# A change to a kernel

A Trainium2 kernel in raw Bass. Each change is traced through the code before it is run; then its result is given, and at the end why.

## The inputs

From the reference program:

~~~python
D_MODEL = 1024
BATCH = 1
SEQ = 512
DEPTH = 2
HEAD_DIM = 64
N_HEADS = 16
D_MIX = N_HEADS * HEAD_DIM
N_HEADS_A = 8
N_KV_A = 2
WINDOW = 128
N_HEADS_B = 4
MOBA_BLOCK = 256
MOBA_TOPK = 3
N_HEADS_C = 4
C_KV_LATENT = 128
N_IDX_HEADS = 4
IDX_DIM = 64
DSA_TOPK = 256
D_FF = 2816
N_BUCKETS = 32
MAX_DISTANCE = 128
RMS_EPS = 1e-6
Q_BLOCK = 128
A_Q = N_HEADS_A * HEAD_DIM
A_KV = N_KV_A * HEAD_DIM
B_QKV = N_HEADS_B * HEAD_DIM
C_Q = N_HEADS_C * HEAD_DIM
C_QIDX = N_IDX_HEADS * IDX_DIM
COL_SIZES = (A_Q, A_KV, A_KV, B_QKV, B_QKV, B_QKV, C_Q, C_KV_LATENT, C_QIDX, IDX_DIM, N_IDX_HEADS)
D_IN = A_Q + 2 * A_KV + 3 * B_QKV + C_Q + C_KV_LATENT + C_QIDX + IDX_DIM + N_IDX_HEADS
GRID_W = 64
CTX_LEN = 256
A_HEADS = 8
A_KV_HEADS = 2
A_WINDOW = 128
A_BLOCK = 128
B_HEADS = 8
NA_ROWS = 8
NA_COLS = 16
QA_W = A_HEADS * HEAD_DIM
KVA_W = A_KV_HEADS * HEAD_DIM
QKVB_W = B_HEADS * HEAD_DIM
EVEN_IN = QA_W + 2 * KVA_W + 3 * QKVB_W
EVEN_OUT = (A_HEADS + B_HEADS) * HEAD_DIM
def setup_inputs(seed=0):
    out = dict(first_inputs(seed))
    for name, value in second_inputs(seed + 1).items():
        if name != "x":
            out[name + "_2"] = value
    return out
def setup_inputs(seed=0):
    import zlib
    import numpy as np
    out = dict(_drawn_inputs(seed))
    spreads = {}
    factors = {'attn_sinks': 8.0,
     'kv_norm_c': 4.72,
     'norm_mix_2': 6.447,
     'a_q_norm_2': 8.0,
     'a_k_norm_2': 8.0,
     'a_sink_2': 8.0,
     'b_q_norm_2': 8.0,
     'b_k_norm_2': 8.0,
     'b_rpb_2': 8.0,
     'o_qa_norm_2': 8.0,
     'o_kva_norm_2': 6.425,
     'o_qn_nope_2': 8.0,
     'o_qn_rope_2': 8.0,
     'o_kn_nope_2': 8.0,
     'o_kn_rope_2': 8.0}
    for name, (base, spread) in spreads.items():
        noise = np.random.default_rng([zlib.crc32(name.encode()), seed]).standard_normal(out[name].shape)
        drawn = base * np.exp(spread * noise) if base else spread * noise
        out[name] = jnp.asarray(drawn.astype(out[name].dtype))
    for name, factor in factors.items():
        out[name] = (out[name] * factor).astype(out[name].dtype)
    return out
~~~

## The kernel

This version passes the check below. Parts that the changes do not touch are left out, as marked.

~~~python
from contextlib import ExitStack
import numpy as np
import concourse.bass as bass
from concourse import mybir
F32 = mybir.dt.float32
F32R = mybir.dt.float32r
ACT = mybir.ActivationFunctionType
ALU = mybir.AluOpType
AX = mybir.AxisListType.X
D = 1024
KC = D // 128
T = 512
CT = 256
NQ = T // 128
HD = 64
DEPTH = 2
# ... lines 17 to 24 left out
N_IN1 = -(-W_IN_COLS // 128)
LAYER1_TILES = 2 * CH1 * 6 + N_IN1 + 8
EVEN_COLS = 2304
N_INE = EVEN_COLS // 128
# ... lines 29 to 35 stand in the diff
    uid = [0]
    def name(base):
        uid[0] += 1
        return f"{base}_{uid[0]}"
    def sb(ctx, base, shape, dt=F32):
        return ctx.enter_context(nc.sbuf_tensor(name(base), shape, dt))
    with top:
        ps = top.enter_context(nc.psum_tensor("ps", [128, 8, 512], F32))
        X = sb(top, "x", [128, KC, T])
        ident = sb(top, "ident", [128, 128])
        ones = sb(top, "ones", [128, 128])
        head_ones = sb(top, "head_ones", [128, 128])
        eps = sb(top, "eps", [128, 1])
# ... lines 49 to 60 left out
        class Sems:
            def __init__(self):
                self.ctx = ExitStack()
                self.all = []
# ... lines 65 to 68 left out
            def clear(self):
                nums = sorted(s.num for s in self.all)
                at = 0
                while at < len(nums):
# ... lines 73 to 75 left out
                    nc.sync.sem_clear(range(nums[at], nums[end] + 1))
                    at = end + 1
# ... lines 78 to 81 left out
        def vec(key, n=KC, at=0):
            a = io["vec_at"][key] + at
            return vecs[:, a:a + n]
        class Stream:
            def __init__(self, ctx, S, tiles, n_raw, n_hl, total=None):
                self.tiles, self.n_raw, self.n_hl = tiles, n_raw, n_hl
                self.total = total or tiles.shape[0]
                self.raw = sb(ctx, "w_raw", [128, n_raw, 1024])
                self.hi = sb(ctx, "w_hi", [128, n_hl, 1024], F32R)
                self.lo = sb(ctx, "w_lo", [128, n_hl, 1024], F32R)
                self.landed = [S("w_landed") for _ in range(n_raw)]
                self.hi_done, self.lo_done, self.used = S("w_hi_done"), S("w_lo_done"), S("w_used")
            def load(self, sp, base=0):
                R = self.n_raw
                rounds, rest = divmod(self.total, R)
                def fetch(r, n):
                    at = base + n
# ... lines 99 to 111 left out
            def split_hi(self, act, n, i=0, step=0):
                if n >= self.total:
                    return
                R, H = self.n_raw, self.n_hl
                act.wait_ge(self.landed[n % R], 16 * (n // R + 1) + i * (16 * step // R))
                if n >= H:
                    act.wait_ge(self.used, n - H + 1 + i * step)
                act.activation(self.hi[:, n % H, :], self.raw[:, n % R, :], ACT.Copy).then_inc(self.hi_done, 1)
            def split_lo(self, dve, n, i=0, step=0):
                if n >= self.total:
                    return
                dve.wait_ge(self.hi_done, n + 1 + i * step)
                dve.tensor_tensor(self.lo[:, n % self.n_hl, :], self.raw[:, n % self.n_raw, :],
                                  self.hi[:, n % self.n_hl, :].bitcast(F32), ALU.subtract
                                  ).then_inc(self.lo_done, 1)
# ... lines 127 to 129 left out
            def ready(self, pe, n, i=0, step=0):
                pe.wait_ge(self.lo_done, n + 1 + i * step)
# ... lines 132 to 134 left out
            def at(self, n, a, b):
                s = n % self.n_hl
                return self.hi[:, s, a:b], self.lo[:, s, a:b]
        def mm3(pe, out, lhs, rhs, start, stop):
            pe.matmul(out, lhs[0], rhs[0], start=start, stop=False)
            pe.matmul(out, lhs[0], rhs[1], start=False, stop=False)
            return pe.matmul(out, lhs[1], rhs[0], start=False, stop=stop)
        class Norm:
            def __init__(self, S, tmp, src, n, gain, shift, out, bank=7, nk=KC):
                self.src, self.n, self.gain, self.shift, self.out, self.bank = src, n, gain, shift, out, bank
                self.nk, self.tmp = nk, tmp
                self.sq_done, self.sum_done, self.root_done, self.inv_done = S("sq"), S("sum"), S("root"), S("inv")
                self.scaled, self.hi_done, self.lo_done = S("scaled"), S("norm_hi"), S("norm_lo")
            def acc(self):
                return ps[:, self.bank, 0:self.n]
            def scalar(self, act, src_ready=None):
                sq, root, h = self.tmp["sq"], self.tmp["root"], self.tmp["h"]
# ... lines 152 to 171 left out
            def tensor(self, pe):
                for c in range(self.nk):
                    pe.wait_ge(self.sq_done, c + 1)
                    pe.matmul(self.acc(), ones[:, :], self.tmp["sq"][:, c % 2, 0:self.n], start=(c == 0),
                              stop=(c == self.nk - 1)).then_inc(self.sum_done, 1)
            def vector(self, dve):
                inv, h = self.tmp["inv"], self.tmp["h"]
                def scale(c):
                    dve.scalar_tensor_tensor(out=h[:, c % 3, 0:self.n], in0=self.src(c), scalar=self.gain(c),
                                             in1=inv[:, 0:self.n], op0=ALU.mult, op1=ALU.mult
                                             ).then_inc(self.scaled, 1)
# ... lines 183 to 201 left out
            def __init__(self, ctx, S, st, first, streams, swiglu, gains, buffers=None, beside=None):
                self.st, self.n0, self.streams, self.swiglu, self.gains = st, first, streams, swiglu, gains
                self.beside = beside
                self.up = 4 if swiglu else 2
                self.per = self.up + 2
                self.chunks = CH1 if swiglu else CH2
                if buffers:
                    self.mid, self.val, self.hi, self.lo = buffers.mid, buffers.val, buffers.hi, buffers.lo
                else:
                    self.mid = [sb(ctx, "mid", [128, 2, s["n"]]) for s in streams]
                    self.val = [sb(ctx, "val", [128, 2, s["n"]]) for s in streams]
                    self.hi = [sb(ctx, "a_hi", [128, 4, s["n"]], F32R) for s in streams]
                    self.lo = [sb(ctx, "a_lo", [128, 4, s["n"]], F32R) for s in streams]
                self.mid_done, self.val_done = S("mid"), S("val")
                self.hi_done, self.lo_done = S("a_hi"), S("a_lo")
                self.down_done, self.x_done = S("down"), S("x_done")
# ... lines 218 to 359 left out
            def __init__(self, S, st, first, streams, gains):
                self.st, self.n0, self.streams, self.gains = st, first, streams, gains
                self.x_done = S("proj_x")
            def tensor(self, pe, o_ready):
                o_ready(pe)
                for g in range(2):
                    for p in range(4):
                        n = self.n0 + 4 * g + p
                        self.st.ready(pe, n)
                        if g == 1 and p == 0 and len(self.streams) > 1:
                            pe.wait_ge(self.x_done, 4)
                        for s, stream in enumerate(self.streams):
                            for q in range(4):
                                for f in range(2):
                                    m = mm3(pe, ps[:, self.bank(g, q, s), 0:stream["n"]],
                                            self.st.at(n, f * 512 + q * 128, f * 512 + q * 128 + 128),
                                            (stream["h"][0][:, 2 * p + f, :], stream["h"][1][:, 2 * p + f, :]),
                                            p == 0 and f == 0, p == 3 and f == 1)
                        m.then_inc(self.st.used, 1)
            def bank(self, g, q, s):
                return q + 4 * (g if len(self.streams) == 1 else s)
            def scalar(self, act):
                for n in range(8):
                    self.st.split_hi(act, self.n0 + n + self.st.n_hl)
# ... lines 384 to 455 left out
                def turn(g):
                    pe.wait_ge(self.out_done, g + 1)
                    for c in range(0, len(self.turns[g]), 4):
                        if turns_done[0] >= 2:
                            pe.wait_ge(self.chunk_lo, turns_done[0] - 1)
                        for j in range(4):
                            m = pe.transpose(ps[:, 4 + turns_done[0] % 2, 128 * j:128 * j + 128],
                                             self.turns[g][c + j][0], ident[:, :])
                        m.then_inc(self.chunk_turned, 1)
                        turns_done[0] += 1
# ... lines 466 to 631 left out
                    "inv": sb(ctx, "inv8", [128, 16]), "den": sb(ctx, "den", [128, 8]),
                    "arg": sb(ctx, "arg", [128, 8]), "es": sb(ctx, "es", [128, 8]), "part": sb(ctx, "part", [128, 2])}
        class HeadTiles:
            def __init__(self, S, work, st, items, rot=None, cos=None, sin=None):
                self.items, self.st, self.w, self.rot, self.cos, self.sin = items, st, work, rot, cos, sin
                self.projected, self.sq_done, self.raw_done, self.sum_done = S("proj"), S("hsq"), S("raw"), S("hsum")
                self.root_done, self.inv_done, self.t_done = S("hroot"), S("hinv"), S("ht")
                self.rotated, self.cos_done, self.sin_done, self.out_done = S("rot"), S("cos"), S("sin"), S("hout")
                self.norms = [sum(not x["plain"] for x in items[:k]) for k in range(len(items) + 1)]
                self.parts = [sum(not x["tiles"] for x in items[:k]) for k in range(len(items) + 1)]
                self.ropes = [sum(x["rope"] for x in items[:k]) for k in range(len(items) + 1)]
            def bank(self, i, a, b):
                return ps[:, 2 * (i % 2):2 * (i % 2) + 2, :].rearrange("p a n -> p (a n)")[:, a:b]
            @staticmethod
            def halves(n):
                return [(0, min(n, 512))] + ([(512, n)] if n > 512 else [])
            def tensor(self, pe):
                items, w = self.items, self.w
                for i in range(len(items) + 2):
# ... lines 651 to 653 left out
                        items[i]["project"](pe, i, self.st.used if items[i]["tiles"] else self.projected)
                    if 1 <= i <= len(items) and not items[i - 1]["plain"]:
                        k, it = i - 1, items[i - 1]
# ... lines 657 to 670 left out
            def scalar(self, act):
                items, w = self.items, self.w
                for i in range(len(items) + 1):
                    if i < len(items):
                        it = items[i]
                        for n in it["tiles"]:
                            self.st.split_hi(act, n + self.st.n_hl)
                        if it["tiles"]:
                            act.wait_ge(self.st.used, it["tiles"][-1] + 1)
# ... lines 680 to 693 left out
                    if i >= 1 and not items[i - 1]["plain"]:
                        k, it = i - 1, items[i - 1]
                        act.wait_ge(self.sum_done, self.norms[k] + 1)
                        if self.norms[k]:
                            act.wait_ge(self.inv_done, self.norms[k])
                        act.activation(w["root"][:, 0:it["n"]],
                                       ps[:, 4:6, :].rearrange("p a n -> p (a n)")[:, 0:it["n"]], ACT.Ln,
                                       bias=eps[:, 0:1], scale=it["scale"]).then_inc(self.root_done, 1)
                        act.wait_ge(self.root_done, self.norms[k] + 1)
                        if self.norms[k]:
                            act.wait_ge(self.t_done, self.norms[k])
                        act.activation(w["inv"][:, 0:it["n"]], w["root"][:, 0:it["n"]], ACT.Exp, scale=-0.5
                                       ).then_inc(self.inv_done, 1)
            def vector(self, dve):
                items, w = self.items, self.w
                for i in range(len(items) + 2):
                    if i < len(items):
                        for n in items[i]["tiles"]:
                            self.st.split_lo(dve, n + self.st.n_hl)
                    if 1 <= i <= len(items) and not items[i - 1]["plain"]:
                        k, it = i - 1, items[i - 1]
                        n = it["n"]
                        dve.wait_ge(self.inv_done, self.norms[k] + 1)
                        dve.wait_ge(self.raw_done, k + 1)
                        if it["rope"]:
                            if k >= 1 and self.ropes[k - 1]:
                                dve.wait_ge(self.out_done, self.ropes[k - 1])
                            dve.scalar_tensor_tensor(out=w["t"][:, self.norms[k] % 2, 0:n], in0=w["raw"][:, self.norms[k] % 2, 0:n],
                                                     scalar=it["gain"], in1=w["inv"][:, 0:n], op0=ALU.mult,
                                                     op1=ALU.mult).then_inc(self.t_done, 1)
                        else:
                            for r, dst in it["dst"]:
                                m = dve.scalar_tensor_tensor(out=dst(0, n), in0=w["raw"][r, self.norms[k] % 2, 0:n],
                                                             scalar=it["gain"][r, :], in1=w["inv"][r, 0:n],
                                                             op0=ALU.mult, op1=ALU.mult)
                            m.then_inc(self.t_done, 1)
                    if 2 <= i and items[i - 2]["rope"]:
                        k, it = i - 2, items[i - 2]
                        t = w["t"][:, self.norms[k] % 2, :]
                        if self.ropes[k]:
                            dve.wait_ge(self.out_done, self.ropes[k])
                        dve.wait_ge(self.t_done, self.norms[k] + 1)
                        dve.tensor_tensor(w["cos"][:, :], t[:, 0:512], self.cos, ALU.mult).then_inc(self.cos_done, 1)
                        dve.wait_ge(self.rotated, self.ropes[k] + 1)
                        dve.tensor_tensor(w["sin"][:, :], ps[:, 6, 0:512], self.sin, ALU.mult
                                          ).then_inc(self.sin_done, 1)
                        dve.wait_ge(self.cos_done, self.ropes[k] + 1)
                        dve.wait_ge(self.sin_done, self.ropes[k] + 1)
                        for r, dst in it["dst"]:
                            m = dve.tensor_tensor(dst(0, 512), w["cos"][r, :], w["sin"][r, :], ALU.add)
                            if it["n"] > 512:
                                m = dve.tensor_copy(dst(512, it["n"]), w["t"][r, self.norms[k] % 2, 512:it["n"]])
                        m.then_inc(self.out_done, 1)
            def all_out(self, eng):
                eng.wait_ge(self.raw_done, len(self.items))
                if self.norms[-1]:
# ... lines 750 to 755 stand in the diff
                tab = sb(ctx, "bias_table", [33, 16])
                hot = sb(ctx, "bucket_lines", [33, 2, 640])
                line = sb(ctx, "line", [8, 2, 640])
                cond = sb(ctx, "cond", [2, D])
# ... lines 760 to 762 left out
                with nc.Block(no_gpsimd_drain=True) as block:
                    @block.sync
                    def _(sp):
                        for dst, src in ((ident, "ident"), (ones, "ones"), (head_ones, "head_ones"), (vecs, "vecs"),
                                         (tab, "bias_table"), (hot, "bucket_lines"), (cond, "cond")):
                            sp.dma_start(dst[:], io[src]).then_inc(small, 16)
# ... lines 769 to 791 left out
                    def _(dve):
                        dve.memset(eps[:], EPS).then_inc(const, 1)
# ... lines 794 to 799 left out
        def conditioning(CX):
            S = Sems()
            with ExitStack() as ctx:
                ctx_in, summed = S("ctx_in"), S("summed")
                sq, root, inv = sb(ctx, "sq", [128, 2, T]), sb(ctx, "root", [128, T]), sb(ctx, "inv", [128, T])
                sq_done, sum_done, root_done, inv_done = S("sq"), S("sum"), S("root"), S("inv")
                with nc.Block(no_gpsimd_drain=True) as block:
# ... lines 807 to 828 left out
                    def _(dve):
# ... lines 830 to 833 left out
                        for layer in range(DEPTH):
                            for half, key, at in ((0, "norm_mix", 8), (1, "norm_mlp", 32)):
                                gain = vec(f"{key}{layer}").rearrange("p (k s) -> p k s", s=1).broadcast_to([128, KC, 2])
# ... lines 837 to 844 left out
        def first_block():
            with ExitStack() as ctx:
# ... lines 847 to 861 left out
                work = sb(ctx, "topk", [128, 1152])
# ... lines 863 to 1126 left out
                        def ready(eng):
                            eng.wait_ge(evac, N_EVAC)
                            eng.wait_ge(kv_out, 2)
                            eng.wait_ge(relu_done, 12)
# ... lines 1131 to 1256 left out
        def gate(layer, half):
            return lambda s, o: mod[:, layer, 24 * half + 16 + o, s:s + 1]
        def even_layer(CX):
            S = Sems()
            N2 = T + CT
            with ExitStack() as ctx:
                Hh, Hl = sb(ctx, "h_hi", [128, KC, T], F32R), sb(ctx, "h_lo", [128, KC, T], F32R)
                Ch, Cl = sb(ctx, "c_hi", [128, KC, CT], F32R), sb(ctx, "c_lo", [128, KC, CT], F32R)
# ... lines 1265 to 1270 left out
                cos, sin = sb(ctx, "cos", [128, T]), sb(ctx, "sin", [128, T])
                rot = sb(ctx, "rot", [128, 128])
# ... lines 1273 to 1276 left out
                def carve(at, shape):
                    n = int(np.prod(shape))
                    v = arena[:, at:at + n]
                    return v if len(shape) == 1 else v.rearrange("p (a n) -> p a n", a=shape[0])
# ... lines 1281 to 1315 left out
                    n = items[i]["tiles"][0]
# ... lines 1317 to 1329 left out
                    return {"project": feature_tile, "n": N2, "plain": False, "ones": head_ones[:, :],
                            "scale": 1.0 / HD, "gain": gain, "rope": rope, "dst": dst, "tiles": [i]}
                def value_item(i, dst):
                    return {"project": token_tile, "n": N2, "plain": True, "rope": False, "tiles": [i],
                            "copies": lambda k: [(dst, ps[:, 2 * (k % 2):2 * (k % 2) + 2, :]
                                                  .rearrange("p a n -> p (a n)")[:, 0:N2]
                                                  .rearrange("p (q n) -> p q n", n=128), 1.0)]}
# ... lines 1337 to 1353 left out
                                  "tiles": [14 + 2 * c, 15 + 2 * c], "copies": copies})
# ... lines 1355 to 1388 left out
                groups = [{"out": O[:, g % 2, :].rearrange("p (a b d) -> p a b d", a=1, d=64), "shape": (1, 8),
# ... lines 1390 to 1398 left out
                proj = Project(S, st, N_INE, xs, gate(0, 0))
                near_in = near_staged
                with nc.Block() as block:
# ... lines 1402 to 1433 left out
                    def _(dve):
# ... lines 1435 to 1445 left out
                        def staged_bias(eng, u):
                            if u in staged:
                                k = staged[u][0]
                                eng.wait_ge(near_in[k % 2], 16 * (k // 2 + 1))
# ... lines 1450 to 1452 left out
        def mlp_layer(layer, CX):
            S = Sems()
            with ExitStack() as ctx:
                xs = [{"n": T, "x": X}] + ([{"n": CT, "x": CX}] if layer < DEPTH - 1 else [])
# ... lines 1457 to 1464 left out
                for s, stream in enumerate(xs):
                    gain, shift = modulation(layer, 1, s)
# ... lines 1467 to 1469 left out
                with nc.Block(no_gpsimd_drain=True) as block:
# ... lines 1471 to 1474 left out
                    def _(pe):
                        for s, norm in enumerate(norms):
                            if s:
                                pe.wait_ge(norms[s - 1].root_done, 1)
                            norm.tensor(pe)
                        mlp.tensor(pe, lambda eng, s, c: eng.wait_ge(norms[s].lo_done, c + 1))
# ... lines 1481 to 1487 left out
                    def _(dve):
                        st.start(st.split_lo, dve)
                        for norm in norms:
                            norm.vector(dve)
                        mlp.vector(dve)
                S.close()
        def odd_layer(CX):
            S = Sems()
# ... lines 1496 to 1502 stand in the diff
                V = sb(ctx, "v", [128, 6, 512])
                arena = sb(ctx, "arena", [128, 6 * N2 + 512])
                cos, sin = sb(ctx, "cos", [128, T]), sb(ctx, "sin", [128, T])
                rot, mla_ones = sb(ctx, "rot", [128, 128]), sb(ctx, "mla_ones", [128, 128])
                zeros = sb(ctx, "zeros", [128, 512])
                gq = sb(ctx, "q_gain", [128, 1])
# ... lines 1509 to 1511 left out
                def carve(at, shape):
                    n = int(np.prod(shape))
                    v = arena[:, at:at + n]
                    return v if len(shape) == 1 else v.rearrange("p (a n) -> p a n", a=shape[0])
# ... lines 1516 to 1524 stand in the diff
                norms = []
                for s, stream in enumerate(xs):
                    gain, shift = modulation(1, 0, s)
                    norms.append(Norm(S, nt, lambda c, x=stream["x"]: x[:, c, :], stream["n"], gain, shift,
                                      lambda part, c, h=stream["h"]: h[part][:, c, :], bank=7))
                raw_q = [V[:, :, :].rearrange("p a n -> p (a n)")[:, 512 * c:512 * c + 512] for c in range(3)]
                raw_k = [V[:, :, :].rearrange("p a n -> p (a n)")[:, 1536 + N2 * c:1536 + N2 * c + N2] for c in range(2)]
                norms.append(Norm(S, nt, lambda c: raw_q[c], T, lambda c: vec("qa_norm", 1, c), None,
                                  lambda part, c: (Qh, Ql)[part][:, c, :], bank=6, nk=3))
                norms.append(Norm(S, nt, lambda c: raw_k[c][:, 0:T], T, lambda c: vec("kva_norm", 1, c), None,
                                  lambda part, c: (Lh, Ll)[part][:, c, 0:T], bank=7, nk=2))
                norms.append(Norm(S, nt, lambda c: raw_k[c][:, T:N2], CT, lambda c: vec("kva_norm", 1, c), None,
# ... lines 1537 to 1539 left out
                def project_x(pe, i, bank, streams):
                    st.ready(pe, i)
                    for s, stream in enumerate(streams):
                        for k in range(KC):
                            if i == 0 or (i == 3 and s == 1):
                                pe.wait_ge(norms[s].lo_done, k + 1)
                            hh, hl = stream["h"]
                            m = mm3(pe, ps[:, bank + s, 0:stream["n"]], st.at(i, 128 * k, 128 * k + 128),
                                    (hh[:, k, :], hl[:, k, :]), k == 0, k == KC - 1)
# ... lines 1549 to 1604 stand in the diff
                             for qb in range(NQ) for h in range(8)]
                    groups = [{"out": O[:, g % 2, :].rearrange("p (a b d) -> p a b d", a=1, d=64), "shape": (1, 8),
                               "minus_sinks": None, "free_after": g - 1 if g >= 2 else None} for g in range(NQ)]
                    turns = {g: [(O[:, g % 2, 128 * c:128 * c + 128],
# ... lines 1609 to 1615 stand in the diff
                        for dst, src in ((cos, "mla_cos"), (sin, "mla_sin"), (rot, "mla_rotation"),
                                         (mla_ones, "mla_ones")):
                            sp.dma_start(dst[:], io[src]).then_inc(small, 16)
                        st.load(sp)
                    @block.tensor
                    def _(pe):
                        norms[0].tensor(pe)
                        pe.wait_ge(norms[0].root_done, 1)
                        norms[1].tensor(pe)
                        for i, (_, ns) in enumerate(latents):
                            if i >= 2:
                                pe.wait_ge(lat_done, i - 1)
                            project_x(pe, i, 2 * (i % 2), xs[:ns]).then_inc(st.used, 1)
# ... lines 1629 to 1631 left out
                        for half in range(2):
# ... lines 1633 to 1635 left out
                            else:
                                pe.wait_ge(atts[0].exped, 32)
                                pe.wait_ge(atts[0].chunk_lo, atts[0].turn_total)
                                pe.wait_ge(atts[0].out_done, NQ)
                            heads[half].tensor(pe)
                            atts[half].tensor(pe, heads[half].all_out)
                        proj.tensor(pe, lambda eng: (atts[1].all_turned(eng), eng.wait_ge(atts[1].out_done, NQ)))
                    @block.scalar
                    def _(act):
# ... lines 1645 to 1647 left out
                        for i, (dst, ns) in enumerate(latents):
                            st.split_hi(act, i + st.n_hl)
                            act.wait_ge(st.used, i + 1)
                            act.activation(dst, ps[:, 2 * (i % 2):2 * (i % 2) + 2, :].rearrange("p a n -> p (a n)")
                                           [:, 0:T if ns == 1 else N2], ACT.Copy).then_inc(lat_done, 1)
                        for k, norm in enumerate(norms[2:]):
                            norm.scalar(act, lambda eng, c: eng.wait_ge(lat_done, 5))
# ... lines 1655 to 1659 left out
                    def _(dve):
                        st.start(st.split_lo, dve)
                        dve.memset(zeros[:, :], 0.0).then_inc(prepared, 1)
                        dve.memset(Q[96:128, :, :], 0.0).then_inc(prepared, 1)
# ... lines 1664 to 1690 left out
        with ExitStack() as second:
            CX = sb(second, "ctx_x", [128, KC, CT])
# ... lines 1693 to 1703 left out
def _rope(width, rows_of_heads, first):
    half = width // 4
    cos, sin = np.ones((128, T), np.float32), np.zeros((128, T), np.float32)
    rot = np.zeros((128, 128), np.float32)
    inv = np.float32(10000.0) ** (-np.arange(half, dtype=np.float32) / np.float32(half))
# ... lines 1709 to 1765 left out
def _pad_cols(w, n):
    out = np.zeros(w.shape[:-1] + (n,), w.dtype)
    out[..., :w.shape[-1]] = w
    return out
def _lay_out(i):
# ... lines 1771 to 1774 left out
    first = []
    order = [15, 16, 17, 14, 10, 11, 5, 4, 0, 1, 2, 3, 6, 7, 8, 9, 12, 13]
    for l in range(DEPTH):
        first += [_swiglu_tiles(i["ffn1_w_gate"][l], i["ffn1_w_up"][l], i["ffn1_w_down"][l]),
                  _k_tiles(_pad_cols(i["w_in"][l], N_IN1 * 128))[order], _out_tiles(i["w_out"][l]),
                  _swiglu_tiles(i["ffn2_w_gate"][l], i["ffn2_w_up"][l], i["ffn2_w_down"][l])]
    t["w_first"] = np.concatenate(first)
    t["w_ada"] = np.concatenate([i["ada_w_2"][l].T.reshape(48, 128, 1024) for l in range(DEPTH)])
    t["w_even"] = np.concatenate([_k_tiles(i["e_w_in_2"][0]), _out_tiles(i["e_w_out_2"][0])])
    t["w_mlp"] = np.concatenate([_mlp_tiles(i["mlp_w1_2"][l], i["mlp_w2_2"][l]) for l in range(DEPTH)])
    w = i["o_w_in_2"][0]
    kr = np.zeros((1024, 128), f)
    kr[:, 64:96] = w[:, 640:672]
# ... lines 1788 to 1797 stand in the diff
        [_cols(i["ffn1_norm"][l]), _cols(i["mix_norm"][l]), _cols(i["ffn2_norm"][l]), _cols(i["kv_norm_c"][l]),
         every(i["attn_sinks"][l])], 1) for l in range(DEPTH)])
    t["w_kv_up"] = np.concatenate([i["w_kv_up_c"][:, :, :64], i["w_kv_up_c"][:, :, :64], i["w_kv_up_c"][:, :, 64:]], 2)
    t["bias_table"] = np.concatenate([i["rel_bias_table"], np.ones((1, 16), f)], 0)
# ... lines 1802 to 1805 left out
    t["near"] = lines.reshape(8, 1920)[:, (1 - a + v) * 128 + 63 - cq + ck].reshape(8, 128, 896)
# ... lines 1807 to 1822 left out
    at, where = 0, {}
# ... lines 1824 to 1843 left out
~~~

## The check

Each version is built for the chip and then run in the instruction-level simulator with its race detector on. The run must end, and the outputs must be finite and agree with the reference within bounds. A version can fail by a data race, a semaphore race, a deadlock, NaN or inf, wrong values, a read of memory that it has not written, or a refusal by the build. The simulator fills memory that was never written with NaN and refuses most reads of bytes that still belong to an earlier tile.

## Change 1, to the kernel above

~~~diff
--- before.py
+++ after.py
@@ -29,7 +29,7 @@
 EVEN_TILES = N_INE + 8
 MLP_TILES = CH2 * 4
 ODD_PAIRS = 8
-ODD_TILES = 6 + 2 * ODD_PAIRS + 8
+ODD_TILES = 6 + 2 * 5 + 8
 TOPK_ROUNDS = 128 // 8
 def program(nc, io):
     top = ExitStack()
@@ -750,6 +750,164 @@
                     eng.wait_ge(self.t_done, self.norms[-1])
                 if self.ropes[-1]:
                     eng.wait_ge(self.out_done, self.ropes[-1])
+        class HeadGroups:
+            RAW, ROOT = 5, 6
+            BLOCKS = 6
+            def __init__(self, S, work, st, items, group, values, rot, cos, sin):
+                self.items, self.st, self.w, self.values = items, st, work, values
+                self.rot, self.cos, self.sin = rot, cos, sin
+                self.projected, self.sq_done, self.raw_done, self.sum_done = S("proj"), S("hsq"), S("raw"), S("hsum")
+                self.root_done, self.inv_done, self.t_done = S("hroot"), S("hinv"), S("ht")
+                self.rotated, self.cos_done, self.sin_done, self.out_done = S("rot"), S("cos"), S("sin"), S("hout")
+                self.v_mm, self.v_out = S("v_mm"), S("v_out")
+                L = len(items)
+                self.groups = [range(a, min(a + group, L)) for a in range(0, L, group)]
+                self.ends = {g[-1]: g for g in self.groups}
+                self.parts = [sum(not x["frees"] for x in items[:k]) for k in range(L + 1)]
+                self.ropes = [sum(x["rope"] for x in items[:k]) for k in range(L + 1)]
+                self.turn_after = {}
+                for g in self.groups:
+                    for k in g:
+                        if items[k]["rope"]:
+                            self.turn_after.setdefault(g[-1] + 2 + k - g[0], []).append(k)
+            def pair(self, i, a, b):
+                return ps[:, 2 * (i % 2):2 * (i % 2) + 2, :].rearrange("p a n -> p (a n)")[:, a:b]
+            @staticmethod
+            def halves(n):
+                return [(0, min(n, 512))] + ([(512, n)] if n > 512 else [])
+            def value_bank(self, j):
+                return (2 * (len(self.items) % 2) + j) % 4
+            def tensor(self, pe):
+                items, w, L = self.items, self.w, len(self.items)
+                def sums(k):
+                    pe.wait_ge(self.sq_done, k + 1)
+                    if k:
+                        pe.wait_ge(self.root_done, k)
+                    for a, b in self.halves(items[k]["n"]):
+                        m = pe.matmul(ps[:, 4 + a // 512, 0:b - a], items[k]["ones"], w["sq"][k % 2][:, a:b],
+                                      start=True, stop=True)
+                    m.then_inc(self.sum_done, 1)
+                def turn(k):
+                    r = self.ropes[k]
+                    pe.wait_ge(self.t_done, k + 1)
+                    if r >= 2:
+                        pe.wait_ge(self.sin_done, r - 1)
+                    pe.matmul(ps[:, 6 + r % 2, 0:512], self.rot, w["raw"][k % self.RAW][:, 0:512],
+                              start=True, stop=True).then_inc(self.rotated, 1)
+                def value_block(j):
+                    if j in (0, 2):
+                        pe.wait_ge(self.raw_done, L - 1 + j // 2)
+                    if j >= 4:
+                        pe.wait_ge(self.v_out, j - 3)
+                    return self.values["project"](pe, j, self.value_bank(j))
+                for i in range(max(L + 1, max(self.turn_after, default=0) + 1)):
+                    if i < L:
+                        if i >= 2:
+                            pe.wait_ge(self.raw_done, i - 1)
+                        items[i]["project"](pe, i, self.st.used if items[i]["frees"] else self.projected)
+                    if 1 <= i <= L:
+                        if i == L:
+                            value_block(0).then_inc(self.v_mm, 1)
+                            value_block(1).then_inc(self.v_mm, 1)
+                        sums(i - 1)
+                        if i == L:
+                            for j in range(2, self.BLOCKS):
+                                value_block(j).then_inc(self.v_mm if j < self.BLOCKS - 1 else self.st.used, 1)
+                    for k in self.turn_after.get(i, ()):
+                        turn(k)
+            def scalar(self, act):
+                items, w, L = self.items, self.w, len(self.items)
+                def inverse_root(k):
+                    act.wait_ge(self.root_done, k + 1)
+                    root = w["root"][k % self.ROOT][:, 0:items[k]["n"]]
+                    act.activation(root, root, ACT.Exp, scale=-0.5).then_inc(self.inv_done, 1)
+                for i in range(L + 1):
+                    if i < L:
+                        it = items[i]
+                        if it["frees"]:
+                            act.wait_ge(self.st.used, it["frees"][-1] + 1)
+                        else:
+                            act.wait_ge(self.projected, self.parts[i] + 1)
+                        if i >= 2:
+                            act.wait_ge(self.sum_done, i - 1)
+                        act.activation(w["sq"][i % 2][:, 0:it["n"]], self.pair(i, 0, it["n"]), ACT.Square
+                                       ).then_inc(self.sq_done, 1)
+                        if i >= self.RAW:
+                            self.item_out(act, i - self.RAW)
+                        act.activation(w["raw"][i % self.RAW][:, 0:it["n"]], self.pair(i, 0, it["n"]), ACT.Copy
+                                       ).then_inc(self.raw_done, 1)
+                        for n in it["tiles"]:
+                            self.st.split_hi(act, n + self.st.n_hl)
+                    if i >= 1:
+                        k, n = i - 1, items[i - 1]["n"]
+                        act.wait_ge(self.sum_done, k + 1)
+                        if k >= self.ROOT:
+                            act.wait_ge(self.t_done, k - self.ROOT + 1)
+                        act.activation(w["root"][k % self.ROOT][:, 0:n],
+                                       ps[:, 4:6, :].rearrange("p a n -> p (a n)")[:, 0:n], ACT.Ln,
+                                       bias=eps[:, 0:1], scale=items[k]["scale"]).then_inc(self.root_done, 1)
+                        for e in self.ends.get(k, ()):
+                            inverse_root(e)
+                for j in range(self.BLOCKS):
+                    if j < self.BLOCKS - 1:
+                        act.wait_ge(self.v_mm, j + 1)
+                    else:
+                        act.wait_ge(self.st.used, self.values["tile"] + 1)
+                    act.activation(self.values["dst"](j), ps[:, self.value_bank(j), :], ACT.Copy).then_inc(self.v_out, 1)
+                self.st.split_hi(act, self.values["tile"] + self.st.n_hl)
+            def vector(self, dve):
+                items, w, L = self.items, self.w, len(self.items)
+                def scale(k):
+                    it, n = items[k], items[k]["n"]
+                    raw, inv = w["raw"][k % self.RAW], w["root"][k % self.ROOT]
+                    dve.wait_ge(self.inv_done, k + 1)
+                    if it["rope"]:
+                        dve.scalar_tensor_tensor(out=raw[:, 0:n], in0=raw[:, 0:n], scalar=it["gain"], in1=inv[:, 0:n],
+                                                 op0=ALU.mult, op1=ALU.mult).then_inc(self.t_done, 1)
+                        return
+                    for r, dst in it["dst"]:
+                        m = dve.scalar_tensor_tensor(out=dst(0, n), in0=raw[r, 0:n], scalar=it["gain"][r, :],
+                                                     in1=inv[r, 0:n], op0=ALU.mult, op1=ALU.mult)
+                    m.then_inc(self.t_done, 1)
+                def turn(k):
+                    it, r, raw = items[k], self.ropes[k], w["raw"][k % self.RAW]
+                    if it["rope"]:
+                        if r:
+                            dve.wait_ge(self.out_done, r)
+                        dve.wait_ge(self.t_done, k + 1)
+                        dve.tensor_tensor(w["cos"], raw[:, 0:512], self.cos, ALU.mult).then_inc(self.cos_done, 1)
+                        dve.wait_ge(self.rotated, r + 1)
+                        dve.tensor_tensor(w["sin"], ps[:, 6 + r % 2, 0:512], self.sin, ALU.mult).then_inc(self.sin_done, 1)
+                        dve.wait_ge(self.cos_done, r + 1)
+                        dve.wait_ge(self.sin_done, r + 1)
+                        for rows, dst in it["dst"]:
+                            m = dve.tensor_tensor(dst(0, 512), w["cos"][rows, :], w["sin"][rows, :], ALU.add)
+                            if it["n"] > 512:
+                                m = dve.tensor_copy(dst(512, it["n"]), raw[rows, 512:it["n"]])
+                        m.then_inc(self.out_done, 1)
+                for i in range(L):
+                    for n in items[i]["tiles"]:
+                        self.st.split_lo(dve, n + self.st.n_hl)
+                    for g in self.groups:
+                        if g[-1] + 1 == i:
+                            for k in g:
+                                scale(k)
+                            for k in g:
+                                turn(k)
+                for k in self.groups[-1]:
+                    scale(k)
+                for k in self.groups[-1]:
+                    turn(k)
+                self.st.split_lo(dve, self.values["tile"] + self.st.n_hl)
+            def all_out(self, eng):
+                eng.wait_ge(self.v_out, self.BLOCKS)
+                eng.wait_ge(self.t_done, len(self.items))
+                eng.wait_ge(self.out_done, self.ropes[-1])
+            def item_out(self, eng, k):
+                if self.items[k]["rope"]:
+                    eng.wait_ge(self.out_done, self.ropes[k] + 1)
+                else:
+                    eng.wait_ge(self.t_done, k + 1)
         def setup():
             S = Sems()
             with ExitStack() as ctx:
@@ -1496,7 +1654,9 @@
             N2 = T + CT
             with ExitStack() as ctx:
                 Hh, Hl = sb(ctx, "h_hi", [128, KC, T], F32R), sb(ctx, "h_lo", [128, KC, T], F32R)
-                Ch, Cl = sb(ctx, "c_hi", [128, KC, CT], F32R), sb(ctx, "c_lo", [128, KC, CT], F32R)
+                with ExitStack() as early:
+                    Ch, Cl = sb(early, "c_hi", [128, KC, CT], F32R), sb(early, "c_lo", [128, KC, CT], F32R)
+                raw_slots = sb(ctx, "head_raw", [128, 2 * KC * CT])
                 Qh, Ql = sb(ctx, "cq_hi", [128, 3, T], F32R), sb(ctx, "cq_lo", [128, 3, T], F32R)
                 Lh, Ll = sb(ctx, "ckv_hi", [128, 2, N2], F32R), sb(ctx, "ckv_lo", [128, 2, N2], F32R)
                 Q, K = sb(ctx, "q", [128, 8, T]), sb(ctx, "k", [128, 8, N2])
@@ -1516,9 +1676,10 @@
                 cx = CX[:, :, :].rearrange("p a n -> p (a n)")
                 nt = {"sq": carve(0, [2, T]), "root": carve(2 * T, [T]), "inv": carve(3 * T, [T]),
                       "h": carve(4 * T, [3, T])}
-                w = {"raw": cx[:, 0:2 * N2].rearrange("p (a n) -> p a n", a=2), "sin": cx[:, 2 * N2:2 * N2 + 512],
-                     "sq": carve(0, [2, N2]), "root": carve(2 * N2, [N2]), "inv": carve(3 * N2, [N2]),
-                     "t": carve(4 * N2, [2, N2]), "cos": carve(6 * N2, [512])}
+                w = {"raw": [raw_slots[:, N2 * k:N2 * k + N2] for k in range(5)],
+                     "root": [carve(N2 * k, [N2]) for k in range(6)],
+                     "sq": [cx[:, N2 * k:N2 * k + N2] for k in range(2)],
+                     "cos": carve(6 * N2, [512]), "sin": cx[:, 2 * N2:2 * N2 + 512]}
                 at = attention_temps(ctx, carve(0, [2, N2]), carve(2 * N2, [2, N2]))
                 O = carve(4 * N2, [2, 512])
                 xs = [{"n": T, "h": (Hh, Hl), "x": X}, {"n": CT, "h": (Ch, Cl), "x": CX}]
@@ -1549,56 +1710,59 @@
                     return m
                 def kr_tile(pe, i, done):
                     project_x(pe, 5, 2 * (i % 2), xs).then_inc(done, 1)
-                def q_tile(n, h):
-                    def go(pe, i, done):
-                        st.ready(pe, n)
-                        for k in range(3):
-                            m = mm3(pe, ps[:, 2 * (i % 2), :], st.at(n, 256 * k + 128 * h, 256 * k + 128 * h + 128),
-                                    (Qh[:, k, :], Ql[:, k, :]), k == 0, k == 2)
-                        m.then_inc(done, 1)
-                    return go
-                def k_tile(n):
+                def k_tile(n, p):
                     def go(pe, i, done):
                         st.ready(pe, n)
                         for s, (a, e) in enumerate(((0, T), (T, N2))):
                             for k in range(2):
-                                m = mm3(pe, ps[:, 2 * (i % 2) + s, 0:e - a], st.at(n, 256 * k, 256 * k + 128),
+                                c = 256 * p + 128 * k
+                                m = mm3(pe, ps[:, 2 * (i % 2) + s, 0:e - a], st.at(n, c, c + 128),
                                         (Lh[:, k, a:e], Ll[:, k, a:e]), k == 0, k == 1)
                         m.then_inc(done, 1)
                     return go
-                def v_tile(n):
+                def q_tile(n, h):
                     def go(pe, i, done):
-                        for j in range(6):
-                            t = slice(128 * j, 128 * j + 128)
-                            for k in range(2):
-                                m = mm3(pe, ps[:, 2 * (i % 2) + j // 4, 128 * (j % 4):128 * (j % 4) + 128],
-                                        (Lh[:, k, t], Ll[:, k, t]), st.at(n, 256 * k + 128, 256 * k + 256), k == 0, k == 1)
+                        for k in range(3):
+                            tile, c = n + (3 * h + k) // 8, 128 * ((3 * h + k) % 8)
+                            st.ready(pe, tile)
+                            m = mm3(pe, ps[:, 2 * (i % 2), :], st.at(tile, c, c + 128), (Qh[:, k, :], Ql[:, k, :]),
+                                    k == 0, k == 2)
+                            if c == 896 and k < 2:
+                                m.then_inc(st.used, 1)
                         m.then_inc(done, 1)
+                    return go
+                def v_block(n):
+                    def go(pe, j, bank):
+                        st.ready(pe, n)
+                        t = slice(128 * j, 128 * j + 128)
+                        for k in range(2):
+                            m = mm3(pe, ps[:, bank, :], (Lh[:, k, t], Ll[:, k, t]), st.at(n, 512 * k, 512 * k + 512),
+                                    k == 0, k == 1)
+                        return m
                     return go
                 kr_rows = slice(64, 96)
                 heads, atts = [], []
                 for half in range(2):
                     items = []
+                    first = 6 + 5 * half
                     if half == 0:
-                        items.append({"project": kr_tile, "n": N2, "plain": False, "ones": mla_ones[:, :], "scale": 1.0,
-                                      "gain": vec("kr_norm", 1), "rope": True, "tiles": [5],
+                        items.append({"project": kr_tile, "n": N2, "ones": mla_ones[:, :], "scale": 1.0,
+                                      "gain": vec("kr_norm", 1), "rope": True, "tiles": [5], "frees": [5],
                                       "dst": [(kr_rows, lambda a, b, h=h: K[64:96, h, a:b]) for h in range(8)]})
                     for p in range(4):
-                        n = 6 + 2 * (4 * half + p)
-                        for h in range(2):
-                            items.append({"project": q_tile(n, h), "n": T, "plain": False, "ones": mla_ones[:, :],
-                                          "scale": 1.0, "gain": gq[:, 0:1], "rope": True, "tiles": [] if h == 0 else [n],
-                                          "dst": [(slice(0, 96), lambda a, b, c=2 * p + h: Q[0:96, c, a:b])]})
-                        items.append({"project": k_tile(n + 1), "n": N2, "plain": False, "ones": head_ones[:, :],
-                                      "scale": 1.0 / HD, "gain": vec("kn_norm", 1), "rope": False, "tiles": [],
+                        items.append({"project": k_tile(first, p), "n": N2, "ones": head_ones[:, :],
+                                      "scale": 1.0 / HD, "gain": vec("kn_norm", 1), "rope": False,
+                                      "tiles": [first] if p == 3 else [], "frees": [first] if p == 3 else [],
                                       "dst": [(slice(64 * h, 64 * h + 64), lambda a, b, c=2 * p + h: K[0:64, c, a:b])
                                               for h in range(2)]})
-                        items.append({"project": v_tile(n + 1), "n": N2, "plain": True, "rope": False, "tiles": [n + 1],
-                                      "copies": lambda k, p=p: [(V[:, :, 128 * p:128 * p + 128],
-                                                                 ps[:, 2 * (k % 2):2 * (k % 2) + 2, :]
-                                                                 .rearrange("p a n -> p (a n)")[:, 0:N2]
-                                                                 .rearrange("p (q n) -> p q n", n=128), 1.0)]})
-                    heads.append(HeadTiles(S, w, st, items, rot[:, :], cos[:, :], sin[:, :]))
+                    for h in range(8):
+                        ends = {2: first + 1, 5: first + 2, 7: first + 3}
+                        items.append({"project": q_tile(first + 1, h), "n": T, "ones": mla_ones[:, :],
+                                      "scale": 1.0, "gain": gq[:, 0:1], "rope": True,
+                                      "tiles": [ends[h]] if h in ends else [], "frees": [first + 3] if h == 7 else [],
+                                      "dst": [(slice(0, 96), lambda a, b, c=h: Q[0:96, c, a:b])]})
+                    values = {"project": v_block(first + 4), "tile": first + 4, "dst": lambda j: V[:, j, :]}
+                    heads.append(HeadGroups(S, w, st, items, 3, values, rot[:, :], cos[:, :], sin[:, :]))
                     units = [{"q": Q[:, h, 128 * qb:128 * qb + 128], "init": NO_MAX,
                               "keys": [(K[:, h, 0:T], 0, T, zeros[:, :]), (K[:, h, T:N2], 512, CT, zeros[:, 0:CT])],
                               "v": [V[:, j, 64 * h:64 * h + 64] for j in range(6)]}
@@ -1609,7 +1773,7 @@
                                   Hh[:, 4 * half + c, 128 * g:128 * g + 128], Hl[:, 4 * half + c, 128 * g:128 * g + 128])
                                  for c in range(4)] for g in range(NQ)}
                     atts.append(Attention(S, at, units, groups, turns))
-                proj = Project(S, st, 6 + 2 * ODD_PAIRS, xs[:1], gate(1, 0))
+                proj = Project(S, st, 16, xs[:1], gate(1, 0))
                 with nc.Block(no_gpsimd_drain=True) as block:
                     @block.sync
                     def _(sp):
@@ -1788,10 +1952,12 @@
     odd = [_k_tiles(np.concatenate([w[:, :640], kr], 1))]
     uq = _pad_cols(i["o_w_uq_2"][0].reshape(3, 128, 16, 96), 128)
     ukv = i["o_w_ukv_2"][0].reshape(2, 128, 16, 2, 64)
-    for p in range(ODD_PAIRS):
-        q = uq[:, :, 2 * p:2 * p + 2].transpose(1, 0, 2, 3).reshape(128, 768)
-        kv = ukv[:, :, 2 * p:2 * p + 2].transpose(1, 0, 3, 2, 4).reshape(128, 512)
-        odd.append(np.stack([_pad_cols(q, 1024), _pad_cols(kv, 1024)]))
+    for half in range(2):
+        h = slice(8 * half, 8 * half + 8)
+        keys = ukv[:, :, h, 0].reshape(2, 128, 4, 128).transpose(1, 2, 0, 3).reshape(1, 128, 1024)
+        queries = uq[:, :, h].transpose(1, 2, 0, 3).reshape(128, 3, 1024).transpose(1, 0, 2)
+        values = ukv[:, :, h, 1].transpose(1, 0, 2, 3).reshape(1, 128, 1024)
+        odd += [keys, queries, values]
     t["w_odd"] = np.concatenate(odd + [_out_tiles(i["o_w_out_2"][0])])
     every = lambda v: np.broadcast_to(v, (128, v.shape[-1]))
     t["layer_vecs"] = np.stack([np.concatenate(
~~~

### Trace

**Step 1, the diff by hunk.**
- ODD_TILES: 6 + 16 + 8 = 30 becomes 6 + 10 + 8 = 24.
- New class HeadGroups: PSUM pairs 0-1 and 2-3 (projection, values), 4-5 (sums), 6-7 (rotation). Semaphores proj, hsq, raw, hsum, hroot, hinv, ht, rot, cos, sin, hout, v_mm, v_out.
- Ch and Cl are allocated in a stack that closes at once; raw_slots, 2·8·256 floats, follows.
- `w`: raw has 5 slots in raw_slots, root 6 slots in the arena, sq 2 slots in cx, cos and sin one each.
- Tile functions and items: four keys, eight queries, then six value blocks per half.
- Project starts at tile 16.
- The weight layout yields keys, queries and values per half.

**Step 2, tile counts.** Does the stream agree with its users? The layout gives 6 latent tiles, then 1 + 3 + 1 per half, which is 10, then 8: 24. Half 0 has first = 6: keys 6, queries 7 to 9, values 10. Half 1 has first = 11 and ends at 15. `Project(S, st, 16, ...)` follows on.

**Step 3, columns of q_tile.** For h = 2, 3h + k is 6, 7, 8: tile first+1 for k = 0, 1, then first+2. At 7, c = 896 and `m.then_inc(st.used, 1)` fires. For h = 5 the index 15 fires with k = 0. For h = 7 the index 23 has k = 2, and the last `m.then_inc(done, 1)` goes to used, since frees is [first+3]. So used rises once per tile, in tile order. The layout `transpose(1, 2, 0, 3)` puts head before k, matching 3h + k.

**Step 4, the aliased memory.** Ch plus Cl take 2·8·256·4 = 16384 bytes, and raw_slots takes the same; five slots of 768 floats use 3840 of 4096. If they share bytes, can raw slot 0 overwrite Ch while kr_tile still reads it? Item 0 has frees [5], and ACT runs `act.wait_ge(self.st.used, it["frees"][-1] + 1)`, used >= 6, an increment attached to the last matmul of kr_tile. The first raw write is after the last Ch read.
The sq slots take cx 0:1536, sin takes 1536:2048, and CX has 2048. The last CX reads belong to norms[1], whose lo_done PE awaits before projecting with Ch. The roots take 0:4608 and cos 4608:5120 of a 5120-wide arena. Ordering of the roots against the small norms rests partly on lines 1629 to 1635, left out; no finding is placed there.

**Step 5, reuse of raw and PSUM.** Raw slot i % 5 is rewritten after `self.item_out(act, i - self.RAW)`, which awaits out_done or t_done of the item five earlier. That out_done follows the sin read of the rotation, so PE and DVE are finished with the slot. Sums wait root_done k before rewriting banks 4-5. Rotation banks 6 + r % 2 wait sin_done r − 1, so r − 2 has been read. Value banks with L = 13 are 2, 3, 0, 1, 2, 3: block 0 waits raw_done 12 (item 11, banks 2-3), block 2 waits 13 (item 12, banks 0-1), and blocks 4 and 5 wait v_out 1 and 2. These hold.

**Step 6, progress in the first trips, half 0.** Items are 0 = kr, 1 to 4 keys, 5 to 12 queries, so L = 13. Groups of 3 from `range(0, L, group)` are [0,1,2], [3,4,5], [6,7,8], [9,10,11], [12]. The rope items are 0 and 5 to 12, with rope index r = 0, then 1 to 8.
DVE trip 3 scales 0 to 2 and turns item 0. PE turns k = 0 at trip 2 + 2 + 0 = 4, after t_done 1. Trip 4 of PE needs nothing from that turn, so both advance.

**Step 7, a middle trip.** Group [6,7,8] is scaled in DVE trip 9; its PE turns come at trips 10, 11, 12. ACT item 11 needs item_out(6), turned at PE trip 10, and item 12 needs item_out(7), turned at trip 11. PE trip 12 needs raw_done 11 (item 10) and sq_done 12 (item 11). DVE stays in trip 9 until PE trip 12. With n_hl of 2 (its value is in left-out lines) tile 10 is split low in DVE trip 10, before values at PE trip 13. A middle trip moves.

**Step 8, the last trips.** What does turn_after hold for the final two groups? The key is `g[-1] + 2 + k - g[0]`.
- Group [9,10,11]: 9 goes to 13, 10 to 14, 11 to 15.
- Group [12]: 12 + 2 + 0 = 14.

So turn_after[14] is [10, 12] and turn_after[15] is [11]. The PE loop runs to max(14, 16) trips, and its rotation order is 9, 10, 12, 11.

Is that order possible? At trip 14, after turn(10), PE meets turn(12): `pe.wait_ge(self.t_done, k + 1)`, t_done >= 13. The thirteenth t_done is scale(12). On DVE, trip 12 does scale 9, 10, 11 and then turn 9, 10, 11; only after the loop comes `for k in self.groups[-1]: scale(k)`.
DVE turn(11) has r = 7 and executes `dve.wait_ge(self.rotated, r + 1)`, rotated >= 8. PE has rotated items 0, 5, 6, 7, 8, 9, 10: seven. The eighth would come from turn(12), which waits for scale(12), queued on DVE behind turn(11).

**Step 9, can anything else break the cycle?** The t_done semaphore is incremented only in scale, once per item, so it stands at 12. The rotated semaphore is incremented only by PE turn and stands at 7. Waits block the following instructions of their engine stream. PE and DVE wait on each other for ever, on every schedule and whatever n_hl is. The ACT engine finishes its values and then waits in attention for PE, through DVE.

**Step 10, half 1 for completeness.** L = 12 gives groups [0-2] to [9-11] with no short group, so the keys never collide. Only the 13-item half has the collision, and it comes first.

**Step 11, weighing.** Memory, PSUM and tile counts hold on the printed lines. The short last group [12] receives an earlier PE trip than item 11, against the DVE order. This cycle is certain, whereas doubts about hidden lines are only possible. The forecast is a deadlock in the odd layer's first half: PE at t_done 13, DVE at rotated 8.

Verdict before the run: it deadlocks (chance of passing: 3 in 100).

### Result

The version deadlocked.

~~~text
DeadlockException: Deadlock detected!
simulate(): machine quiescent with 16 timeline(s) still parked — deadlock:
  Core 0: DVE waits for PE, PE waits for DVE.
  The program has branches, so an instruction said to be still to come may never run.
  Core 0: DVE is stuck at I-19011 (TensorTensor, kernel.py:880): rot_365 (Sem126) is 7 and must be >= 8. PE I-16085 (Matmult, kernel.py:795) would add 1, but comes 1 instruction after I-16084, where PE is stuck; 1 more instruction would add to it.
  Core 0: PE is stuck at I-16084 (EventSemaphore, just before kernel.py:795): ht_364 (Sem127) is 12 and must be >= 13. DVE I-19016 (TensorS
~~~

## Trying a fix

Step 8 found this fault. `rot_365` at 7, wanted 8, is where DVE stands in turn(11); `ht_364` at 12, wanted 13, is where PE stands before turn(12). The message is cut inside the DVE instruction that would raise it. The key line must never give a later item an earlier trip.

~~~diff
--- before.py
+++ after.py
@@ -770,5 +770,5 @@
                     for k in g:
                         if items[k]["rope"]:
-                            self.turn_after.setdefault(g[-1] + 2 + k - g[0], []).append(k)
+                            self.turn_after.setdefault(max([g[-1] + 2 + k - g[0], *self.turn_after]), []).append(k)
             def pair(self, i, a, b):
                 return ps[:, 2 * (i % 2):2 * (i % 2) + 2, :].rearrange("p a n -> p (a n)")[:, a:b]
~~~

Item 12 moves to trip 15, behind item 11 in the same list, so PE rotates 9, 10, 11, 12 as DVE does. Rotated reaches 8, turn(11) ends, scale(12) raises t_done to 13 and turn(12) follows. All other keys already rise and stay as they were; the loop still has 16 trips. Banks 6 and 7 alternate in item order. The remaining risk is a race or a wrong value in the attention or in half 1, which the deadlock hid. Chance of passing: 86 in 100.

The patched version passed the check.

The run confirms that the running maximum in the key removes the deadlock, and that in the simulator nothing behind it in the attention or in half 1 fails; the patched version was not run on a chip. The patch cures the fault and gives up no workable overlap, since only item 12 moves, from trip 14 to 15. Moving `scale(12)` ahead on DVE would not do: `rotated` would then count item 12's rotation as item 11's.

## Why change 1 failed

Two in-order streams each wait for an increment that stands behind the other's wait; that rule comes from the code. Before the change, `HeadTiles` had no groups: DVE turned item `i - 2` in trip `i`, and scaled each later item in its own trip, so no short group could reorder them; PE's rotation lines are left out, and likely kept the same lag. A chip would hang too (not run): the Trainium skill, under "Debugging Trainium Hangs", lists an unsatisfiable set of semaphore waits as a usual cause of a kernel hang.

The trace in hindsight. The forecast was right, by the true cause. Steps 8 and 9 decided it, and both hold. Step 9's side remark "The ACT engine finishes its values" holds on the printed lines: PE issues all value blocks at trip 13, before trip 14, so ACT can finish them; its next words, "then waits in attention for PE", rest on left-out lines. Step 4 left the arena's ordering to left-out lines and step 7 guessed n_hl; neither touches the cycle. The pass of the patched version settles the doubt over the arena aliasing for the simulator alone.

To carry over. When work is regrouped and one engine's schedule is computed by a per-group formula, list its order through a short last group and compare it item by item with the other engine's order.
